# A change to a kernel

A Trainium2 kernel in raw Bass. Each change is traced through the code before it is run; then its result is given, and at the end why.

## The inputs

From the reference program:

~~~python
D_MODEL = 1024
BATCH = 1
SEQ = 256
DEPTH = 2
GRID_W = 64
CTX_LEN = 256
N_MIXERS = 2
N_MAMBA = (DEPTH + 1) // 2
N_HYENA = DEPTH // 2
DEEPNORM_ALPHA = (2 * DEPTH) ** 0.25
DEEPNORM_BETA = (8 * DEPTH) ** -0.25
LN_EPS = 1e-5
RMS_EPS = 1e-5
SSM_INNER = 2 * D_MODEL
SSM_HEAD_DIM = 64
SSM_HEADS = SSM_INNER // SSM_HEAD_DIM
SSM_GROUPS = 4
SSM_STATE = 128
SSM_CHUNK = 128
SSM_CONV = 3
SSM_CONV_DIM = SSM_INNER + 2 * SSM_GROUPS * SSM_STATE
SSM_IN_DIM = SSM_INNER + SSM_CONV_DIM + 2 * SSM_HEADS
HYENA_ORDER = 2
HYENA_SHORT = 3
HYENA_EMB = 33
HYENA_FF = 64
HYENA_INNER_MLPS = 2
HYENA_STEEP_DECAY = 0.3
HYENA_GENTLE_DECAY = 1.5
HYENA_TARGET = 1e-2
HYENA_NORM_EPS = 1e-6
PEER_HEADS = 8
PEER_NKEYS = 128
PEER_EXPERTS = PEER_NKEYS * PEER_NKEYS
PEER_DK = 256
PEER_TOPK = 16
PEER_BLOCK = 128
kernel_name = 'hybrid_ssd_hyena_peer_dit'
~~~

The reference program's inputs, by name, type and shape:

~~~text
x: float32 [1, 256, 1024]
c: float32 [1, 1024]
ctx: float32 [1, 256, 1024]
c_ctx: float32 [1024]
ada_w: float32 [2, 1024, 6144]
ada_b: float32 [2, 6144]
ln_g: float32 [2, 2, 1024]
ln_b: float32 [2, 2, 1024]
m_w_in: float32 [1, 1024, 5184]
m_conv_w: float32 [1, 3, 3, 3072]
m_conv_b: float32 [1, 3072]
m_a_log: float32 [1, 2, 32]
m_dt_bias: float32 [1, 2, 32]
m_d: float32 [1, 32]
m_norm_w: float32 [1, 2048]
m_w_out: float32 [1, 2048, 1024]
h_w_in: float32 [1, 1024, 3072]
h_conv_w: float32 [1, 3, 3072]
h_conv_b: float32 [1, 3072]
h_f_w1: float32 [1, 33, 64]
h_f_b1: float32 [1, 64]
h_f_w2: float32 [1, 2, 64, 64]
h_f_b2: float32 [1, 2, 64]
h_f_w3: float32 [1, 64, 4096]
h_freq: float32 [1, 64]
h_bias: float32 [1, 2, 1024]
h_w_out: float32 [1, 1024, 1024]
p_wq: float32 [2, 1024, 2048]
p_k1: float32 [2, 8, 128, 128]
p_k2: float32 [2, 8, 128, 128]
p_u: float32 [2, 16384, 1024]
p_v: float32 [2, 16384, 1024]
~~~

## The kernel

This version passes the check below. Parts that the changes do not touch are left out, as marked.

~~~python
import math
from contextlib import ExitStack
import concourse.bass as bass
from concourse import mybir
F32 = mybir.dt.float32
F32R = mybir.dt.float32r
U32 = mybir.dt.uint32
ACT = mybir.ActivationFunctionType
ALU = mybir.AluOpType
AX = mybir.AxisListType
P = 128
D = 1024
KD = D // P
T = 256
# ... lines 15 to 17 left out
DEPTH = 2
ALPHA = (2 * DEPTH) ** 0.25
EPS = 1e-5
INNER = 2 * D
# ... lines 22 to 29 left out
PARTS = 6
ADA_FIRST = (KD + 2, 0)
FRONT_PARTS = 3
ADA_TILES = PARTS * KD
FRONT_ROWS = 3
Z_DOTS = (2,) * 8
# ... lines 36 to 52 left out
BY_TILE = (2, 3)
NROW = 2 * PH
BLK = 256
RING = 4
HYENA_RING = 5
# ... lines 58 to 64 stand in the diff
UVR = 8
DIAG = 8
LOWEST = -3.0e38
V_CW, V_CB, V_NW = 0, 216, 240
V_HCW, V_HCB, V_HB, V_C, V_AB = 256, 328, 352, 368, 384
V_LAG = V_AB + DEPTH * ADA_TILES
V_LNG = V_LAG + TT
V_LNB = V_LNG + 2 * DEPTH * KD
V_COLS = V_LNB + 2 * DEPTH * KD
# ... lines 74 to 78 left out
SPECTRA = ((0, 256, 0), (P, 256, 0), (1024, P, 1), (512 + P, 256, 1), (1280, P, 0))
(DC_F0, DC_F1, DC_F2, DC_B1, DC_B0, DC_B3, DC_IF2, DC_IF3, DC_IB2, DC_IB3, DC_TF2, DC_TB3) = range(12)
class BankPlan:
# ... lines 82 to 84 left out
    def use(self, key, bank):
        assert key not in self.where, key
        self.where[key] = (bank, self.count[bank], 0)
        self.count[bank] += 1
    def loop(self, rounds, uses):
        per = [sum(b == bank for _, b in uses) for bank in range(8)]
        seen = [0] * 8
        for key, bank in uses:
            assert key not in self.where, key
# ... lines 94 to 100 left out
class Ring:
    def __init__(self, buffers, loaded):
        self.buffers, self.loaded = buffers, loaded
        self.blocks, self.done = [], []
    def add(self, block, done):
        self.blocks.append(block)
        self.done.append(done)
        return self, len(self.blocks) - 1
# ... lines 109 to 112 left out
        self.sem, self.n = sem, 0
# ... lines 114 to 121 left out
def build_in(nc, A, out, ctx):
    sems = {}
    def sem(name):
        if name not in sems:
            sems[name] = ctx.enter_context(nc.semaphore(name))
        return sems[name]
    def sb(scope, name, shape, dt=F32):
        return scope.enter_context(nc.sbuf_tensor(name, shape, dt))
    cst = sb(ctx, "constants", [P, 7, P])
    vec = sb(ctx, "channel_vectors", [P, V_COLS])
    xres = sb(ctx, "x_residual", [P, TT, D])
    wring = [sb(ctx, f"weight_block{s}", [P, 2048]) for s in range(RING)]
    lnb = sb(ctx, "ln_gain_bias", [P, 2, D])
    gate = [sb(ctx, f"gate{j}", [P, D]) for j in range(2)]
    s_col = sb(ctx, "silu_c_columns", [P, KD, 2])
    silu_and_products = sb(ctx, "silu_c_row_and_products", [P, 2 * D])
    s_row, dotj = (silu_and_products[:, j * D:(j + 1) * D] for j in range(2))
    ada = [sb(ctx, f"modulation_columns{l}", [P, PARTS, KD]) for l in range(DEPTH)]
# ... lines 140 to 144 left out
    ps = [banks[:, b, :] for b in range(8)]
# ... lines 146 to 148 left out
    with ExitStack() as s:
# ... lines 150 to 178 left out
        with ExitStack() as x:
            sb(x, "first_x_tokens_", [P, 2, INNER])
            out_w = [sb(x, f"out_weights{j}", [P, 2, D]) for j in range(2)]
            uT = sb(x, "output_input_T", [P, TT, INNER // P, P])
            out_w += [sb(x, f"out_weights{j}", [P, 2, D]) for j in range(2, 6)]
# ... lines 184 to 195 left out
    skip = [gate[0][:, j * GW:(j + 1) * GW] for j in range(2)]
# ... lines 197 to 203 left out
    front_parts = [gate[p // 2][0:2, (p % 2) * 512:(p % 2) * 512 + (512, 512, 256)[p]] for p in range(FRONT_PARTS)]
    c_rows = [s_row[:, :], work[:, 3072:4096]]
    zs = [work[:, j * 512:(j + 1) * 512] for j in range(2)]
    diagonal0 = [work[:, (1 + j) * D:(2 + j) * D] for j in range(2)]
# ... lines 208 to 217 left out
    gate.append(sb(ctx, "gate2", [P, D]))
    with ExitStack() as s:
        tT = sb(s, "t_T", [P, KD, T])
        qT = [sb(s, f"q_T{j}", [P, 2, T]) for j in range(2)]
        prod = sb(s, "dot_products", [P, D])
        dg = [sb(s, f"weight_diagonal{j}", [P, P]) for j in range(DIAG)]
        sc = sb(s, "scores", [P, PH, TT, 2, NK])
        uv = [sb(s, "expert_rows0", [P, 2 * D])]
# ... lines 226 to 246 left out
        uv += [sb(s, f"expert_rows{j}", [P, 2 * D]) for j in (1, 2)]
        fc = sb(s, "filter_constants", [P, 2 * D])
        last_rows = sb(s, f"expert_rows{UVR - 1}", [P, 2 * D])
        uv += [sb(s, f"expert_rows{j}", [P, 2 * D]) for j in range(3, UVR - 1)] + [last_rows]
# ... lines 251 to 259 left out
    dcy = [qT[t][:, :, :].rearrange("p a t -> p (a t)") for t in range(TT)]
    with ExitStack() as s:
        hhT = sb(s, "hyena_input_T", [P, KD, T])
        hub = [sb(s, f"hyena_conv_in{j}", [P, 2, T]) for j in range(2)]
        hc = sb(s, "hyena_constants", [P, H_COLS])
# ... lines 265 to 271 stand in the diff
        Yf = sb(s, "spectrum_product", [P, 4, D])
        hring += [sb(s, f"hyena_weight_block{j}", [P, 2048]) for j in (3, 4)]
# ... lines 274 to 279 stand in the diff
    def query_half(h):
        return (dotj, gate[2][:, :])[h].rearrange("p (k c) -> p k c", k=4)
    def spectrum(o, i, c):
        if i == 4:
            return gate[2 * o][:, c]
        n = 4 * o + i
        return wring[n // 2][:, (n % 2) * D + c.start:(n % 2) * D + c.stop]
    plan = BankPlan()
    full = [sem(f"bank{b}_full") for b in range(8)]
    read = [sem(f"bank{b}_read") for b in range(8)]
    def plan_peer(l):
# ... lines 291 to 320 left out
        if l == 0:
            for m in range(PIECES):
                for t in range(TT):
                    for side in range(2):
                        plan.use(("hflt", m, t, side), 4 + side)
# ... lines 326 to 360 left out
    for h in range(2):
        plan.use(("gate", 0, 0, h), 4 + h)
# ... lines 363 to 366 left out
    for h in range(2):
        plan.use(("gate", 0, 1, h), 2 + h)
# ... lines 369 to 371 left out
    for t in range(TT):
        for j in range(2):
            plan.use(("hhT", t, j), 2 + 2 * t + j)
# ... lines 375 to 384 left out
    for i, b in enumerate(HYENA_BLOCKS):
        plan.use(("hu", b), 6 + i % 2)
# ... lines 387 to 391 left out
            plan_inv(0, i - 7)
        if i == 8:
            for h in range(2):
                plan.use(("gate", 1, 0, h), 2 + h)
# ... lines 396 to 402 stand in the diff
    weight_ring = Ring(wring, [sem(f"weight_block{s}_loaded") for s in range(RING)])
    query_rings = [Ring([w], [sem(f"query_block{b}_loaded")]) for b, w in ((4, late_scores), (5, fc), (6, silu_and_products))]
    hyena_ring = Ring(hring, [sem(f"hyena_weight_block{s}_loaded") for s in range(HYENA_RING)])
    def columns(name, b):
        return A[name][b].rearrange("p (k c) -> p k c", k=KD)
    def rows(name, b):
        return A[name][b].rearrange("p (k c) -> p k c", k=2)
    place = {}
# ... lines 411 to 415 left out
    def by_bank(key):
        b, n = plan(key)
        return full[b], n + 1
    def stage(name, b0, aps, done, ring=weight_ring):
        for n, ap in enumerate(aps):
            place[name, b0 + n] = ring.add(ap, done(b0 + n))
    def split_done(name, n):
        return sem("weights_lo"), SPLIT[name] + 2 * (n + 1)
    ada_dots = [4 * FRONT_ROWS]
    def stage_ada(l, b0, b1, ring=weight_ring):
        for b in range(b0, b1):
            ada_dots[0] += 2
            place[f"ada{l}_rows", b] = ring.add(rows(f"ada_rows{l}", b), (sem("modulation_rows_used"), ada_dots[0]))
    stage("ada0", 0, [A["ada_shift"][n].rearrange("p (k c) -> p k c", k=4) for n in range(4)] + [columns("ada_scale", 0)],
          lambda n: by_bank(("ada0", n // 2)) if n in (1, 3, 4) else by_count())
    for n in range(XBC_CT // 2):
        stage("xbc", n, [columns("m_in_blocks", INNER // BLK + CONV_TILES[2 * n] // 2)], lambda n: split_done("xbc", n))
        if 1 <= n < 5:
            stage_ada(1, n - 1, n)
        elif 6 <= n < 8:
            stage_ada(0, FRONT_ROWS + n - 6, FRONT_ROWS + n - 5)
    stage_ada(0, FRONT_ROWS + 2, FRONT_ROWS + 4)
    staged = FRONT_ROWS + 4
    for b in range(8):
        stage("z", b, [columns("m_in_blocks", b)], lambda n: by_bank(("z", n)))
        upto = FRONT_ROWS + 4 + sum(Z_DOTS[:b + 1]) // 2
        stage_ada(0, staged, upto)
        staged = upto
    stage_ada(0, staged, staged + 4)
    stage_ada(1, 4, 8)
    late_queries = [(0, r) for r in BY_TILE]
    def stage_queries(l):
        for b in range(8):
            if (l, b) == (0, HALVED):
                continue
            ring = query_rings[b - 4] if b == 4 or l and 4 < b < 7 else weight_ring
            stage(("wq", l), b, [columns(f"wq_blocks{l}", b)], lambda n: by_bank((f"q{n}", l, 1) if n <= 1 else ("q", l, n, 1) if (l, n) in late_queries else ("q", l, n)), ring)
    stage_queries(0)
# ... lines 454 to 463 stand in the diff
    def phase_end(eng, n):
        eng.drain().then_inc(phase, 1)
        eng.wait_ge(phase, 5 * n)
    def wait_read(eng, key, i=0):
# ... lines 468 to 482 left out
    def half_block(name, q):
        ring, n = place[name, q // 2]
        w = ring.buffers[ring.slot(n)[0]]
        return w[:, :].rearrange("p (k c) -> p k c", k=KD)[:, :, (q % 2) * P:(q % 2 + 1) * P]
    def block_in(eng, at):
        ring, n = at
        slot, loaded = ring.slot(n)
        eng.wait_ge(ring.loaded[slot], loaded)
        return ring.buffers[slot]
# ... lines 492 to 502 left out
    def _(sp):
# ... lines 504 to 508 left out
        def weights(n0, n1, ring=weight_ring):
            for n in range(n0, n1):
                if n >= len(ring.buffers):
                    sp.wait_ge(*ring.done[n - len(ring.buffers)])
                slot = ring.slot(n)[0]
                k = ring.blocks[n].shape[1]
                dst = ring.buffers[slot][:, :].rearrange("p (k c) -> p k c", k=k)
                sp.dma_start(dst, ring.blocks[n]).then_inc(ring.loaded[slot], 16)
        def at(*key):
            return place[key][1]
# ... lines 519 to 526 left out
        def front(b):
            sp.dma_start(front_rows[b], rows("ada_rows0", b)).then_inc(sem(f"front_rows{b}_in"), 16)
# ... lines 529 to 533 left out
        weights(0, 2)
        front(1)
        weights(2, 4)
        front(2)
        weights(4, 6)
# ... lines 539 to 542 left out
        weights(6, 7)
# ... lines 544 to 546 left out
        weights(7, at("ada0_rows", FRONT_ROWS + 2))
# ... lines 548 to 557 left out
        weights(at("ada0_rows", FRONT_ROWS + 2), at("z", 0))
        sp.wait_ge(sem("x_weighted_first_used"), 2)
        ln_rows(0, 0)
        weights(at("z", 0), at("z", 2) + 1)
        wait_full(sp, ("S2", 1, GROUPS - 1))
        for b in (4, 5):
            sp.dma_start(out_w[b], rows("m_out_blocks", b)).then_inc(sem(f"out_weights{b}_in"), 16)
        sp.wait_ge(sem("scan_mixed"), 1)
        for b in range(OUT_BLOCKS):
            if b not in (4, 5):
                sp.dma_start(out_w[b], rows("m_out_blocks", b)).then_inc(sem(f"out_weights{b}_in"), 16)
            if b + 3 < 8:
                weights(at("z", b + 2) + 1, at("z", b + 3) + 1)
        sp.wait_ge(sem("sine"), 3)
        sp.dma_start(hdram, hid[:, 0, :]).then_inc(sem("hidden_stored"), 16)
        weights(at("z", 7) + 1, at("ada1_rows", 6))
# ... lines 574 to 577 left out
        weights(at("ada1_rows", 6), at(("wq", 0), 3) + 1)
        for h in range(2):
            wait_full(sp, ("gate", 0, 1, h))
        weights(0, 1, query_rings[0])
# ... lines 582 to 588 left out
        weights(at(("wq", 0), HALVED + 1), at(("wq", 0), 7) + 1)
        wait_full(sp, ("q", 0, HALVED))
        for side in range(2):
            sp.dma_start(hidden[side * HY_FF:(side + 1) * HY_FF, :], hdram).then_inc(sem("filter_in"), 16)
# ... lines 593 to 607 left out
        sp.wait_ge(uv_loaded[slot], landed)
        for j in range(HYENA_RING):
            sp.wait_ge(sem("combined"), n - UVR + 1 + j + 1)
            weights(j, j + 1, hyena_ring)
# ... lines 612 to 624 stand in the diff
        ln_row(1)
        for t in range(TT):
            for h in range(2):
                sp.wait_ge(sem("out_halves"), 2 * t + h + 1)
# ... lines 629 to 631 left out
    def _(pe):
        mm = nc.tensor.matmul
        def begin(key, i=0):
            b, n = plan(key, i)
            pe.wait_ge(read[b], n)
            return b
        def filter_network(j):
            b = begin(("hid", j))
            if j == 0:
                pe.wait_ge(sem("filter_network_in"), 112)
                last = mm(ps[b][0:HY_FF, 0:T], fw1, feat, start=True, stop=True)
            else:
                pe.wait_ge(sem("sine"), j)
                last = mm(ps[b][0:HY_FF, 0:T], fw2[:, j - 1, :], hid[:, 0, :], start=True, stop=True)
            last.then_inc(full[b], 1)
        def gate_rows(l, j):
            pe.wait_ge(sem("gate_diagonals"), 2 * l + j + 1)
            diagonals = gdiag[:, :] if l else diagonal0[j]
            for h in range(2):
                b = begin(("gate", l, j, h))
                mm(ps[b][:, :], cst[:, C_ONE, :], diagonals[:, h * 512:(h + 1) * 512], start=True, stop=True).then_inc(full[b], 1)
        pe.wait_ge(sem("ones_row_set"), 1)
        for row in range(2):
            pe.wait_ge(sem("silu_c_rows"), row + 1)
            for h in range(2):
                b = begin(("c_row", row, h))
                mm(ps[b][:, :], ones_row, lnb[0:1, row, h * 512:(h + 1) * 512], start=True, stop=True).then_inc(full[b], 1)
# ... lines 659 to 669 left out
        for p in range(FRONT_PARTS):
            b = begin(("ada0", p))
            n = front_parts[p].shape[1]
            for k in range(KD):
                w = block_in(pe, place["ada0", 2 * p + (k // 4 if p < 2 else 0)])
                j = k % 4 if p < 2 else k
                last = mm(ps[b][0:2, 0:n], s_col[:, k, :], w[:, j * n:(j + 1) * n], start=(k == 0), stop=(k == KD - 1))
# ... lines 677 to 683 left out
        def step_rows():
            pe.wait_ge(sem("dt_weights_lo"), 1)
            b = begin("dt_rows")
            for k in range(KD):
                for n, (lhs, rhs) in enumerate(((dthi, hThi), (dthi, hTlo), (dtlo, hThi))):
                    last = mm(ps[b][0:2 * HEADS, :], lhs[:, k, :], rhs[:, k, :], start=(k + n == 0), stop=(k == KD - 1 and n == 2))
# ... lines 690 to 697 left out
        def decay_sums():
# ... lines 699 to 705 left out
            ]):
                for j, (m, c, h) in enumerate(terms):
                    last = mm(ps[b][:, n * HEADS:(n + 1) * HEADS], cst[:, m, :], a_t[:, c, h],
                              start=(j == 0), stop=(j == len(terms) - 1))
            last.then_inc(full[b], 1)
        def running_sums():
            pe.wait_ge(sem("a_twice"), 1)
            b = begin("sums")
            for n in range(4):
                last = mm(ps[b][0:2 * HEADS, n * P:(n + 1) * P], a_twice[:, n, :, :].rearrange("p s h -> p (s h)"), cst[:, (C_LE, C_GE)[n % 2], :], start=True, stop=True)
# ... lines 716 to 724 left out
        for q in range(XBC_CT):
# ... lines 726 to 728 left out
            for k in range(KD):
                if q == 0:
                    pe.wait_ge(sem("mixer_input_lo"), k + 1)
                for n, (lhs, rhs) in enumerate(((whi, hThi), (whi, hTlo), (wlo, hThi))):
                    last = mm(ps[b][:, c0:2 * T], lhs[q % 2][:, k, :], rhs[:, k, c0:2 * T], start=(k + n == 0), stop=(k == KD - 1 and n == 2))
# ... lines 734 to 736 left out
            elif q == 3:
                step_columns()
            elif q == 12:
                decay_sums()
            elif q == 14:
# ... lines 742 to 785 left out
        for i in range(2 * GROUPS):
# ... lines 787 to 796 left out
            mm(ps[b][:, 0:P], bcT[:, g, c * P:(c + 1) * P], ct_, start=True, stop=True).then_inc(full[b], 1)
            for d in range(2):
# ... lines 799 to 802 left out
                mm(ps[b][:, :], ct_, st, start=True, stop=True).then_inc(full[b], 1)
# ... lines 804 to 869 left out
        def first_half_scores(l, a):
# ... lines 871 to 874 left out
            mm(ps[b][:, a * P:(a + 1) * P], qT[0][:, a, 0:P], kT[:, PH * a, :], start=True, stop=True).then_inc(full[b], 1)
# ... lines 876 to 901 left out
        def peer(l):
# ... lines 903 to 924 left out
            def tile_scores(r, t):
                wait_read(pe, ("q", l, r, t))
                b = begin(("sc", l, r, t))
                for a in range(2):
                    last = mm(ps[b][:, a * P:(a + 1) * P], qT[r % 2][:, a, t * P:(t + 1) * P], kT[:, PH * a + r, :], start=True, stop=True)
                last.then_inc(full[b], 1)
            def scores(r):
                wait_read(pe, ("q", l, r))
                b = begin(("sc", l, r))
                for t in range(TT):
                    for a in range(2):
                        last = mm(ps[b][:, (2 * t + a) * P:(2 * t + a + 1) * P], qT[r % 2][:, a, t * P:(t + 1) * P], kT[:, PH * a + r, :],
                                  start=True, stop=True)
                last.then_inc(full[b], 1)
            def combine(s_, k):
# ... lines 940 to 942 left out
                for h in range(2):
# ... lines 944 to 946 left out
                    last = mm(ps[b][:, :], dg[n % DIAG][:, :], uv[slot][:, D + h * 512:D + (h + 1) * 512],
# ... lines 948 to 953 left out
            def ln_broadcast(j):
                pe.wait_ge(sem("ln_row_in"), 32 * (l + 1))
                for i in (2 * j, 2 * j + 1):
                    b = begin(("ln_row", l, i))
                    mm(ps[b][:, :], cst[0:1, C_ONE, :], lnb[0:1, i // 2, (i % 2) * 512:(i % 2 + 1) * 512], start=True, stop=True).then_inc(full[b], 1)
            def filter_products(m, second, k):
                if not second and k in (1, 8):
# ... lines 961 to 964 left out
                    for side in range(2):
                        b = begin(("hflt", m, t, side))
                        f = slice(side * HY_FF, (side + 1) * HY_FF)
                        mm(ps[b][:, :], hidden[f, t * P:(t + 1) * P], w3[f, :, :], start=True, stop=True).then_inc(full[b], 1)
                elif not second and k == 14:
                    pe.wait_ge(sem("filter_squares"), m + 1)
                    b = begin(("hnorm", m))
                    for j, w in enumerate((FC_WS, FC_W1, FC_WD, FC_W1)):
                        last = mm(ps[b][:, :], fc[:, w:w + P], sqr[:, j, :], start=(j == 0), stop=(j == 3))
                    last.then_inc(full[b], 1)
                elif second and k in (1, 3, 7, 9, 11):
                    i = k // 2 if k < 4 else k // 2 - 1
                    col, step_, side = SPECTRA[i]
                    b = begin(("hspec", m, i))
                    for t in range(TT):
                        last = mm(ps[b][:, :], fc[:, col + t * step_:col + t * step_ + P], sd[:, side, t, :],
# ... lines 981 to 985 left out
            for s_ in range(PSTEPS):
# ... lines 987 to 990 left out
                for k in range(TOPK):
# ... lines 992 to 1004 left out
                    elif r < PH and k in chunks:
                        n = chunks.index(k)
                        queries(r, n // 2, 4 * (n % 2), 4 * (n % 2) + 4)
                    elif r < PH and k == chunks[-1] + 2:
# ... lines 1009 to 1045 left out
        def hyena_tile(n, t):
            w = block_in(pe, place["hin", n])
            b = plan(("hu", n))[0] if t else begin(("hu", n))
            for c in range(2):
                for k in range(KD):
                    if n == HYENA_BLOCKS[0] and c == 0 and k % 4 == 0:
                        wait_read(pe, ("hhT", t, k // 4))
                    last = mm(ps[b][:, c * T + t * P:c * T + (t + 1) * P], w[:, k * BLK + c * P:k * BLK + (c + 1) * P], hhT[:, k, t * P:(t + 1) * P],
                              start=(k == 0), stop=(k == KD - 1))
            if t == TT - 1:
                last.then_inc(full[b], 1)
        for n in HYENA_BLOCKS[0:EARLY_BLOCKS]:
            hyena_tile(n, 0)
# ... lines 1059 to 1072 stand in the diff
                b = begin(("vtok", o, j))
                for t in range(TT):
                    for c in range(2):
# ... lines 1076 to 1087 stand in the diff
                    b = begin(("vs", o, n, part))
                    mm(ps[b][:, :], hc[:, col:col + P], vtok[:, part ^ f, h * 512:(h + 1) * 512], start=True, stop=True).then_inc(full[b], 1)
        def inverse(o, h):
            pe.wait_ge(sem("spectrum_done"), 8 * o + 4 * (h + 1))
            for c2 in (2 * h, 2 * h + 1):
                b = begin(("inv", o, c2))
                for c in range(2):
                    for side, pair_ in enumerate(((0, 3), (1, 2))):
                        at_ = c * T + side * P
                        for k in pair_:
                            last = mm(ps[b][:, at_:at_ + P], Yf[:, k, (2 * c2 + c) * P:(2 * c2 + c + 1) * P],
                                      hc[:, H_INV + k * P:H_INV + (k + 1) * P], start=(k == pair_[0]), stop=(k == pair_[1]))
                last.then_inc(full[b], 1)
        for n in HYENA_BLOCKS[EARLY_BLOCKS:5]:
            hyena_block(n)
        signal_tokens(0, 0)
        hyena_block(1)
        signal_spectrum(0, 0)
        hyena_block(2)
        signal_tokens(0, 1)
        signal_spectrum(0, 1)
        hyena_block(3)
        inverse(0, 0)
        hyena_block(4)
        inverse(0, 1)
        gate_rows(1, 0)
# ... lines 1114 to 1123 stand in the diff
            for k in range(k0, k1):
                if t == 0:
                    pe.wait_ge(sem("order_done"), 8 + k + 1)
                w = block_in(pe, place["hout", k // 2])
                for h in range(2):
                    key = ("hout", 2 * t + h)
                    b = begin(key) if k == 0 else plan(key)[0]
                    last = mm(ps[b][:, :], hv[:, k, t * P:(t + 1) * P], w[:, (k % 2) * D + h * 512:(k % 2) * D + (h + 1) * 512],
                              start=(k == 0), stop=(k == KD - 1))
# ... lines 1133 to 1140 stand in the diff
        first_queries(1, 0, 1, 0, 4)
        first_half_scores(1, 0)
        first_queries(1, 0, 1, 4, KD)
        hyena_out(1, 4, 5)
        first_half_scores(1, 1)
        hyena_out(1, 5, KD)
# ... lines 1147 to 1151 left out
    def _(pool):
        def peer(l):
            for s_ in range(PSTEPS):
                for k in range(TOPK):
                    if s_ == 0 and k == 0:
                        pool.wait_ge(sem("first_experts_chosen"), l + 1)
                    elif k == (8 if s_ == 0 else 0):
# ... lines 1159 to 1162 left out
                    elif n < UVR - 2:
# ... lines 1164 to 1171 left out
        wait_full(pool, ("hout", 3))
        peer(1)
    @block.scalar
    def _(act):
# ... lines 1176 to 1196 left out
        def gate_copy(l, j):
            for h in range(2):
                copy_out(("gate", l, j, h), gate[j + l * j][:, h * 512:(h + 1) * 512])
        def weights_hi(name, hi, q, used):
            j = len(hi)
            block_in(act, place[name, q // 2])
# ... lines 1203 to 1229 left out
        for q in range(XBC_CT + 2):
# ... lines 1231 to 1233 left out
            elif q == 5:
                step_exponential()
            elif q == 8:
                act.wait_ge(sem("dt_plus_one"), 1)
                f(dtw[:, 3, :], dtw[:, 2, :], ACT.Ln).then_inc(sem("dt_log"), 1)
            elif q == 13:
# ... lines 1240 to 1242 left out
            elif q == 12:
# ... lines 1244 to 1247 left out
            elif q == 16:
                copy_out("sums", sums, lambda b: b[0:2 * HEADS, :])
            elif q == XBC_CT:
# ... lines 1251 to 1353 left out
        def ln_root(l, j, t):
            act.wait_ge(sem("ln_variance"), TT * (2 * l + j) + t + 1)
            f(small[:, t, 15:16], small[:, t, 14:15], ACT.Sqrt).then_inc(sem("ln_root"), 1)
        ln_root(0, 0, 0)
        def peer(l):
# ... lines 1359 to 1420 left out
            def filter_squares(m):
# ... lines 1422 to 1426 left out
                for side in range(2):
                    for t in range(TT):
                        last = f(sqr[:, 2 * side + t, :], sd[:, side, t, :], ACT.Square)
# ... lines 1430 to 1440 left out
            if l:
                ln_root(l, 0, 1)
            for s_ in range(PSTEPS):
                for k, width in turns(s_):
# ... lines 1445 to 1459 left out
                    if l == 0 and s_ == 0 and k == 2:
                        ln_root(0, 0, 1)
# ... lines 1462 to 1474 left out
                    if l == 0 and s_ >= PH:
# ... lines 1476 to 1478 left out
                        if k == 0 and second:
                            if m == 0:
                                ln_root(l, 1, 0)
                            norm_root(m)
                    if l and s_ == PH + 1 and k == 0:
                        ln_root(l, 1, 0)
# ... lines 1485 to 1493 left out
        ln_root(0, 1, 1)
        def hyena_block(i):
            n = HYENA_BLOCKS[i]
            b = wait_full(act, ("hu", n))
            for c in range(2):
                ct = 2 * n + c
                f(hyena_u(ct), ps[b][:, c * T:(c + 1) * T], ACT.Identity, scale=vec[:, V_HCW + 24 + ct:V_HCW + 24 + ct + 1],
                  bias=vec[:, V_HCB + ct:V_HCB + ct + 1])
            if i >= 2:
                act.wait_ge(sem("hyena_conv"), i - 1)
            copy_out(("hu", n), hub[i % 2][:, :, :].rearrange("p a b -> p (a b)"))
        def signal_tokens(o, h):
            for j in (2 * h, 2 * h + 1):
                copy_out(("vtok", o, j), vtok[:, :, j * 2 * P:(j + 1) * 2 * P], lambda b: b[:, :].rearrange("p (t c) -> p t c", t=TT))
        for i in range(5):
            hyena_block(i)
        signal_tokens(0, 0)
        for i in (5, 6):
            hyena_block(i)
        signal_tokens(0, 1)
        for i in (7, 8):
            hyena_block(i)
        gate_copy(1, 0)
        hyena_block(9)
        signal_tokens(1, 0)
# ... lines 1519 to 1526 stand in the diff
    def _(dve):
        step = Chain(sem("vector_steps"))
        V = nc.vector
        tt, ts, stt = V.tensor_tensor, V.tensor_scalar, V.scalar_tensor_tensor
        def after(n):
            dve.wait_ge(step.sem, n)
        def bc(ap, n, width):
            return ap.unsqueeze(2).to_broadcast([P, n, width])
        ada_dots_done = [0]
        def modulation_dot(l, m, row=0):
            b, half_ = divmod(m - ADA_FIRST[l], 2)
# ... lines 1538 to 1543 stand in the diff
                for h in range(2):
                    wait_read(dve, ("c_row", row, h))
            if ada_dots_done[0]:
                dve.wait_ge(sem("modulation_rows_used"), ada_dots_done[0])
            o = ada_c if row else ada[l]
            stt(dotj[:, :], weights_, 1.0, c_rows[row], ALU.mult, ALU.mult,
                accum_out=o[:, m // KD, m % KD:m % KD + 1]).then_inc(sem("modulation_rows_used"), 1)
            ada_dots_done[0] += 1
        def modulation_bias(l, part):
            dve.wait_ge(sem("modulation_rows_used"), ada_dots_done[0])
            o = V_AB + l * ADA_TILES + part * KD
            after(step(stt(ada[l][:, part, :], ada[l][:, part, :], 1.0 if part in (1, 4) else 0.0, vec[:, o:o + KD], ALU.add, ALU.add)))
        def fold_gain(l, pair):
            o = KD * (2 * l + pair - 1)
            shift, scale = ada[l][:, 3 * pair, :], ada[l][:, 3 * pair + 1, :]
            after(step(tt(folded[:, :], scale, vec[:, V_LNB + o:V_LNB + o + KD], ALU.mult)))
            step(tt(shift, shift, folded[:, :], ALU.add))
            after(step(tt(scale, scale, vec[:, V_LNG + o:V_LNG + o + KD], ALU.mult)))
        def gate_diagonal(l, j):
            dve.wait_ge(sem("modulation_rows_used"), ada_dots_done[0])
            diagonals = gdiag[:, :] if l else diagonal0[j]
            if l and j:
                wait_full(dve, ("gate", 1, 0, 1))
            tt(diagonals.rearrange("p (k c) -> p k c", k=KD), ident.unsqueeze(1).to_broadcast([P, KD, P]),
               ada[l][:, GATES[j], :].unsqueeze(2).to_broadcast([P, KD, P]), ALU.mult).then_inc(sem("gate_diagonals"), 1)
# ... lines 1569 to 1594 left out
        for b in range(FRONT_ROWS):
            for row in range(2):
                for m in range(ADA_FIRST[0] + 2 * b, ADA_FIRST[0] + 2 * b + 2):
                    modulation_dot(0, m, row)
# ... lines 1599 to 1605 left out
        dve.wait_ge(sem("modulation_rows_used"), ada_dots_done[0])
# ... lines 1607 to 1839 left out
        def ln_stats(l, j, t, keys):
            if t == 0:
                if l + j == 0:
                    dve.wait_ge(sem("x_in"), 16)
                for h in range(2):
                    wait_read(dve, ("gate", l, j, h))
# ... lines 1846 to 1859 left out
        def ln_part(l, h):
            b = wait_full(dve, ("peer_out", l, h))
            c = slice(h * 512, (h + 1) * 512)
            tt(lnt[:, h, :], ps[b][:, :], gate[1 + l][:, c], ALU.mult).then_inc(read[b], 1)
# ... lines 1864 to 1875 left out
        def ln_norm(l, j, t):
            dve.wait_ge(sem("ln_root"), TT * (2 * l + j) + t + 1)
# ... lines 1878 to 1886 left out
        def ln_last(t):
            ln_rows(1, 1)
            n = step(stt(xres[:, t, :], xres[:, t, :], small[:, t, 12:13], lnb[:, 0, :], ALU.subtract, ALU.mult))
            dve.wait_ge(sem("ln_root"), TT * 3 + t + 1)
# ... lines 1891 to 1903 left out
        def peer(l, keys):
# ... lines 1905 to 1953 left out
            def choose_first():
# ... lines 1955 to 1960 left out
                for h in range(2):
# ... lines 1962 to 1974 left out
                    for a in range(2):
                        part = each[:, 8 * a:8 * a + 8, :]
# ... lines 1977 to 1991 left out
            def filter_sides(m, t):
# ... lines 1993 to 1998 left out
                for side in range(2):
                    b = wait_full(dve, ("hflt", m, t, side))
                    tt(lnt[:, side, :], ps[b][:, :], dcy[t], ALU.mult).then_inc(read[b], 1)
                for side in range(2):
                    wait_read(dve, ("hflt", m, t, side))
# ... lines 2004 to 2031 left out
            for s_ in range(PSTEPS):
# ... lines 2033 to 2039 left out
                for k, width in turns(s_):
# ... lines 2041 to 2051 left out
                    elif l and s_ == 0 and 1 <= n < 5:
                        for piece in range(2):
                            choose(1, 2 * (n - 1) + piece)
                    elif s_ == 1 and n < 4:
                        for piece in range(2):
                            choose(2, 2 * n + piece)
                    elif 0 < s_ < PH and n < 4:
                        choose(s_ + 1, 4 + n)
                    elif 0 < s_ < PH - 1:
                        choose(s_ + 2, n - 4)
                    elif s_ == PH - 1:
                        for piece in range(2):
                            choose(s_ + 2, 2 * (n - 4) + piece)
                    elif s_ >= PH and s_ + 2 < PSTEPS:
# ... lines 2066 to 2071 left out
                    if l == 0 and s_ == PSTEPS - 2 and k == 2:
                        for part in range(2):
                            modulation_bias(1, part)
                        fold_gain(1, 0)
                    if s_ == PH and k == 2:
                        for h in range(2):
                            wait_read(dve, ("gate", l, 1, h))
# ... lines 2079 to 2094 left out
        modulate_tile(("hhT",), hhT, 1, 0, 0)
# ... lines 2096 to 2098 left out
        modulate_tile(("hhT",), hhT, 1, 0, 1)
        dots1 = [2 * KD]
        def hyena_block(i):
            m = HYENA_BLOCKS[i]
            wait_read(dve, ("hu", m))
            for c in range(2):
                ct = 2 * m + c
                u, o = hub[i % 2][:, c, :], hyena_u(ct)
                def tap(j):
                    return vec[:, V_HCW + 24 * j + ct:V_HCW + 24 * j + ct + 1]
                n = step(stt(o[:, 1:T], u[:, 0:T - 1], tap(0), o[:, 1:T], ALU.mult, ALU.add))
                after(n)
                last = stt(o[:, 0:T - 1], u[:, 1:T], tap(2), o[:, 0:T - 1], ALU.mult, ALU.add)
            last.then_inc(sem("hyena_conv"), 1)
            for _ in range(HYENA_DOTS[i]):
                modulation_dot(1, dots1[0])
                dots1[0] += 1
        def fold_signal(o, h):
            for j in (2 * h, 2 * h + 1):
                if o == 0:
                    dve.wait_ge(sem("hyena_conv"), j + 1)
# ... lines 2120 to 2126 left out
        def spectrum_products(o, h):
            for n in (2 * h, 2 * h + 1):
                fr = n % 2
                c = slice(h * 512, (h + 1) * 512)
                if o + n:
                    dve.wait_ge(sem("spectrum_done"), 8 * o + 2 * n)
                b0 = wait_full(dve, ("vs", o, n, 0))
                b1 = wait_full(dve, ("vs", o, n, 1))
                fa, fb, fg = spectrum(o, fr, c), spectrum(o, 2 + fr, c), spectrum(o, 4 if fr == 0 else 1, c)
                step(tt(ytm[:, 0, :], ps[b0][:, :], fa, ALU.mult))
                tt(ytm[:, 2, :], ps[b0][:, :], fb, ALU.mult).then_inc(read[b0], 1)
                k = step(tt(ytm[:, 1, :], ps[b1][:, :], fb, ALU.mult))
                tt(ytm[:, 3, :], ps[b1][:, :], fg, ALU.mult).then_inc(read[b1], 1)
                after(k)
                tt(Yf[:, fr, c], ytm[:, 0, :], ytm[:, 1, :], ALU.subtract).then_inc(sem("spectrum_done"), 1)
                wait_read(dve, ("vs", o, n, 0))
                wait_read(dve, ("vs", o, n, 1))
                tt(Yf[:, 2 + fr, c], ytm[:, 2, :], ytm[:, 3, :], ALU.add).then_inc(sem("spectrum_done"), 1)
# ... lines 2145 to 2162 left out
        for i in range(6):
            hyena_block(i)
# ... lines 2165 to 2168 left out
            if i == 4:
                modulation_bias(1, 2)
                gate_diagonal(1, 0)
        spectrum_products(0, 0)
        hyena_block(6)
        spectrum_products(0, 1)
        hyena_block(7)
        order_gate(0, 0)
        fold_signal(1, 0)
        hyena_block(8)
# ... lines 2179 to 2194 stand in the diff
        ln_stats(1, 1, 1, [("peer_out", 1, j) for j in range(4)])
        ln_last(1)
def filter_tables(np):
    tok, frq = np.arange(T), np.concatenate([np.arange(0, T, 2), np.arange(1, T, 2)])
# ... lines 2199 to 2220 left out
def shape_constants(np):
# ... lines 2222 to 2239 left out
    rates = np.abs(np.linspace(math.log(1e-2) / 1.5, math.log(1e-2) / 0.3, D, dtype=f32))
# ... lines 2241 to 2254 left out
def column_blocks(np, w):
    return np.ascontiguousarray(w.reshape(KD, P, -1, BLK).transpose(2, 1, 0, 3)).reshape(-1, P, KD * BLK)
# ... lines 2257 to 2261 left out
def kernel(**inputs):
# ... lines 2263 to 2273 left out
    for l in range(DEPTH):
        given[f"ada_rows{l}"] = row_blocks(np, given["ada_w"][l].T[ADA_FIRST[l] * P:])
        given[f"wq_blocks{l}"] = column_blocks(np, given["p_wq"][l])
    given["ada_shift"] = np.ascontiguousarray(given["ada_w"][0][:, 0:D].reshape(2, 4, P, 2, 512).transpose(3, 0, 2, 1, 4)).reshape(4, P, 4 * 512)
    given["ada_scale"] = column_blocks(np, given["ada_w"][0][:, D:ADA_FIRST[0] * P])
# ... lines 2279 to 2281 left out
    given["h_out_blocks"] = row_blocks(np, given["h_w_out"][0])
# ... lines 2283 to 2288 left out
    for l in range(DEPTH):
        given[f"p_uv{l}"] = np.concatenate([u[l], v[l]], axis=1)
    keys = np.concatenate([given.pop("p_k1"), given.pop("p_k2")], axis=1)
    given["p_keys_T"] = np.ascontiguousarray(keys.transpose(0, 3, 1, 2)).reshape(DEPTH, P, NROW * NK)
    for name, a in given.items():
        arrays[f"in_{name}"] = a
        aps[name] = nc.dram_tensor(f"in_{name}", a.shape, mybir.dt.from_np(a.dtype), kind="ExternalInput").ap()
    out = nc.dram_tensor("out_x", (1, T, D), F32, kind="ExternalOutput").ap()
# ... lines 2297 to 2299 left out
~~~

## The check

Each version is built for the chip and then run in the instruction-level simulator with its race detector on. The run must end, and the outputs must be finite and agree with the reference within bounds. A version can fail by a data race, a semaphore race, a deadlock, NaN or inf, wrong values, a read of memory that it has not written, or a refusal by the build. The simulator fills memory that was never written with NaN and refuses most reads of bytes that still belong to an earlier tile.

## Change 1, to the kernel above

~~~diff
--- before.py
+++ after.py
@@ -58,7 +58,9 @@
 SPLIT = {"xbc": 0}
 EARLY_BLOCKS = 2
 HYENA_BLOCKS = (8, 9, 10, 11, 0, 1, 2, 3, 4, 5, 6, 7)
-HYENA_DOTS = (2, 2, 2, 2, 3, 3, 3, 3, 3, 3, 3, 3)
+HYENA_DOTS = (2, 2, 2, 2, 5, 3, 3, 3, 3, 3, 0, 0)
+HYENA_STAGED = (1, 2, 2, 3, 4, 6, 8, 10, 11, 13, 14, 14)
+HELD_ROWS = 22
 PSTEPS = TT * PH
 UNITS = PSTEPS * TOPK
 PAIR = 2
@@ -265,7 +267,7 @@
         gdiag = sb(s, "gate_diagonals", [P, D])
         hx = sb(s, "hyena_x_T", [P, 2 * KD, T])
         hring = [sb(s, "hyena_weight_block0", [P, 2048])]
-        sb(s, "hyena_gap", [P, 1280])
+        gap = sb(s, "hyena_gap", [P, 1280])
         vtok = sb(s, "hyena_v_tokens", [P, TT, D])
         ytm = sb(s, "spectrum_tmp", [P, 4, 512])
         hring += [sb(s, f"hyena_weight_block{j}", [P, 2048]) for j in (1, 2)]
@@ -274,6 +276,7 @@
         hv = sb(s, "hyena_v_T", [P, KD, T])
         hsd = sb(s, "hyena_folded_T", [P, KD, T])
         hyf, hyt = (lnt[:, j, :].rearrange("p (c t) -> p c t", c=2) for j in range(2))
+    held_rows = (gate[1][:, :], gap[:, 0:D])
     def hyena_u(ct):
         return hx[:, ct, :] if ct < 2 * KD else hv[:, ct - 2 * KD, :]
     hdram = nc.dram_tensor("hidden_scratch", [HY_FF, T], F32).ap()
@@ -396,7 +399,7 @@
     plan_inv(1, 0)
     plan_inv(1, 1)
     for h in range(2):
-        plan.use(("gate", 1, 1, h), 4 + h)
+        plan.use(("gate", 1, 1, h), 2 + h)
     for j in range(4):
         plan.use(("hout", j), (6, 7, 0, 1)[j])
     plan_peer(1)
@@ -454,10 +457,13 @@
     staged = 8
     for i, b in enumerate(HYENA_BLOCKS):
         stage("hin", b, [columns("h_in_blocks", b)], lambda n: by_bank(("hu", n)), hyena_ring)
-        upto = 8 + (sum(HYENA_DOTS[:i + 1]) + 1) // 2
-        stage_ada(1, staged, upto, hyena_ring)
-        staged = upto
-    stage("hout", 0, [rows("h_out_blocks", b) for b in range(4)], lambda n: by_bank(("hout", 3)), hyena_ring)
+        stage_ada(1, staged, 8 + HYENA_STAGED[i], hyena_ring)
+        staged = 8 + HYENA_STAGED[i]
+    stage("hout", 0, [rows("h_out_blocks", b) for b in range(2)], lambda n: by_bank(("hout", 3)), hyena_ring)
+    assert staged == HELD_ROWS
+    ada_dots[0] += 2
+    stage_ada(1, HELD_ROWS + 1, HELD_ROWS + 2, hyena_ring)
+    stage("hout", 2, [rows("h_out_blocks", b) for b in range(2, 4)], lambda n: by_bank(("hout", 3)), hyena_ring)
     stage_queries(1)
     uv_loaded = [sem(f"expert_rows{j}_loaded") for j in range(UVR)]
     phase = sem("phase_ended")
@@ -612,13 +618,18 @@
         phase_end(sp, 1)
         weights(HYENA_RING, 8, hyena_ring)
         sp.dma_start(hc[:], A["hyena_constants"]).then_inc(sem("hyena_in"), 16)
-        weights(8, len(hyena_ring.blocks), hyena_ring)
+        weights(8, at("hin", HYENA_BLOCKS[8]), hyena_ring)
+        sp.wait_ge(sem("hyena_conv"), 1)
+        for j in range(2):
+            sp.dma_start(held_rows[j], rows("ada_rows1", HELD_ROWS)[:, j, :]).then_inc(sem("held_rows_in"), 16)
+        weights(at("hin", HYENA_BLOCKS[8]), len(hyena_ring.blocks), hyena_ring)
         ln_rows(1, 0)
         sp.wait_ge(sem("spectrum_done"), 8 * ORDER)
         weights(at(("wq", 1), 0), at(("wq", 1), 3) + 1)
         wait_full(sp, ("hout", 1))
         keys(1)
         weights(1, 2, query_rings[0])
+        sp.wait_ge(sem("gate_diagonals"), 2 * DEPTH)
         for ring in query_rings[1:]:
             weights(0, 1, ring)
         weights(at(("wq", 1), 7), at(("wq", 1), 7) + 1)
@@ -1059,14 +1070,17 @@
         hyena_transposes(1)
         for n in HYENA_BLOCKS[0:EARLY_BLOCKS]:
             hyena_tile(n, 1)
+        def hyena_half(n, c):
+            w = block_in(pe, place["hin", n])
+            b = plan(("hu", n))[0] if c else begin(("hu", n))
+            for k in range(KD):
+                last = mm(ps[b][:, c * T:(c + 1) * T], w[:, k * BLK + c * P:k * BLK + (c + 1) * P], hhT[:, k, :],
+                          start=(k == 0), stop=(k == KD - 1))
+            if c:
+                last.then_inc(full[b], 1)
         def hyena_block(n):
-            w = block_in(pe, place["hin", n])
-            b = begin(("hu", n))
             for c in range(2):
-                for k in range(KD):
-                    last = mm(ps[b][:, c * T:(c + 1) * T], w[:, k * BLK + c * P:k * BLK + (c + 1) * P], hhT[:, k, :],
-                              start=(k == 0), stop=(k == KD - 1))
-            last.then_inc(full[b], 1)
+                hyena_half(n, c)
         def signal_tokens(o, h):
             for j in (2 * h, 2 * h + 1):
                 pe.wait_ge(sem("signal_folded"), 2 * o + h + 1)
@@ -1076,12 +1090,12 @@
                         last = nc.tensor.transpose(ps[b][:, (2 * t + c) * P:(2 * t + c + 1) * P],
                                                    hsd[:, 2 * j + c, t * P:(t + 1) * P], ident)
                 last.then_inc(full[b], 1)
-        def signal_spectrum(o, h):
+        def signal_spectrum(o, h, sides=(0, 1)):
             if o + h == 0:
                 pe.wait_ge(sem("hyena_in"), 16)
             for j in (2 * h, 2 * h + 1):
                 wait_read(pe, ("vtok", o, j))
-            for n in (2 * h, 2 * h + 1):
+            for n in (2 * h + side for side in sides):
                 f = n % 2
                 for part in range(2):
                     col = H_FWD + (2 * part + f) * P
@@ -1114,10 +1128,12 @@
         hyena_block(5)
         signal_tokens(1, 0)
         hyena_block(6)
+        signal_tokens(1, 1)
         signal_spectrum(1, 0)
-        signal_tokens(1, 1)
-        hyena_block(7)
-        signal_spectrum(1, 1)
+        hyena_half(7, 0)
+        signal_spectrum(1, 1, (0,))
+        hyena_half(7, 1)
+        signal_spectrum(1, 1, (1,))
         inverse(1, 0)
         inverse(1, 1)
         def hyena_out(t, k0, k1):
@@ -1133,8 +1149,8 @@
                     if k == KD - 1:
                         last.then_inc(full[b], 1)
         hyena_out(0, 0, KD)
+        hyena_out(1, 0, 2)
         gate_rows(1, 1)
-        hyena_out(1, 0, 2)
         tile_transposes(1, 0)
         hyena_out(1, 2, 4)
         first_queries(1, 0, 0, 0, KD)
@@ -1519,8 +1535,8 @@
         hyena_block(10)
         signal_tokens(1, 1)
         hyena_block(11)
+        ln_root(1, 0, 0)
         gate_copy(1, 1)
-        ln_root(1, 0, 0)
         peer(1)
         ln_root(1, 1, 1)
     @block.vector
@@ -1538,6 +1554,9 @@
             if l == 0 and b < FRONT_ROWS:
                 dve.wait_ge(sem(f"front_rows{b}_in"), 16)
                 weights_ = front_rows[b][:, half_, :]
+            elif (l, b) == (1, HELD_ROWS):
+                dve.wait_ge(sem("held_rows_in"), 32)
+                weights_ = held_rows[half_]
             else:
                 weights_ = block_in(dve, place[f"ada{l}_rows", b])[:, half_ * D:(half_ + 1) * D]
             if ada_dots_done[0] in (0, 2):
@@ -2179,16 +2198,19 @@
         order_gate(0, 1)
         fold_signal(1, 1)
         hyena_block(9)
+        for part in (3, 4):
+            modulation_bias(1, part)
+        fold_gain(1, 1)
         hyena_block(10)
         spectrum_products(1, 0)
+        spectrum_products(1, 1)
         hyena_block(11)
-        spectrum_products(1, 1)
         order_gate(1, 0)
         order_gate(1, 1)
-        for part in range(3, PARTS):
-            modulation_bias(1, part)
+        for m in range(2 * HELD_ROWS, ADA_TILES):
+            modulation_dot(1, m)
+        modulation_bias(1, 5)
         gate_diagonal(1, 1)
-        fold_gain(1, 1)
         ln_stats(1, 0, 0, [("hout", j) for j in range(4)])
         ln_norm(1, 0, 0)
         peer(1, [("hout", j) for j in range(4)])
~~~

### Trace

1. The hunks in order.
- Constants: `HYENA_DOTS` is redistributed; `HYENA_STAGED` and `HELD_ROWS = 22` are new.
- `hyena_gap` gets the name `gap`, same size. `held_rows` is `gate[1]` and `gap[:, 0:D]`.
- Plan: `("gate",1,1,h)` moves from banks 4,5 to 2,3.
- Staging: row blocks follow the table; row 22 leaves the ring; row 23 sits between `hout` 1 and 2.
- SP: ring load split at `hin` 4, wait `hyena_conv` >= 1, two held loads, wait `gate_diagonals` >= 4.
- PE: `hyena_half`, `sides`, reordered tail; `gate_rows(1,1)` after `hyena_out(1,0,2)`.
- ACT: `ln_root(1,0,0)` before `gate_copy(1,1)`.
- DVE: held branch in `modulation_dot`; biases, fold, spectra and last dots moved.

2. Dot counts. `dots1` starts at 16. The table sums to 8+5+15 = 28, so block 9 ends at 44 = 2*22. The final loop does m = 44..47, so all 48 tiles occur once. With `ADA_FIRST[1] = 0`, m = 44, 45 are row block 22 and m = 46, 47 are block 23. Staged rows are 8..21, the assert holds at 22, and `ada_dots[0] += 2` counts the held pair. Staging order equals dot order, so the `modulation_rows_used` thresholds still match.

3. Ring numbering: 0 hin8, 1 r8, 2 hin9, 3 r9, 4 hin10, 5 hin11, 6 r10, 7 hin0, 8 r11, 9 hin1, 10 r12, 11 r13, 12 hin2, 13 r14, 14 r15, 15 hin3, 16 r16, 17 r17, 18 hin4, 19 r18, 20 hin5, 21 r19, 22 r20, 23 hin6, 24 r21, 25 hin7, 26 hout0, 27 hout1, 28 r23, 29 hout2, 30 hout3. Load n waits for the user of n-5.

4. Does a DVE dot wait for a load that waits for DVE?
- i=4 uses m 24..28, up to r14 (13), which needs r11 used (i=3). Load 12 before it needs hin0, whose copy DVE has already awaited.
- i=6 uses m 32..34, up to r17 (17), which needs hin2, the block i=6 itself, matmuls finished.
- i=7 uses up to r18 (19), which needs r15, used at i=5.
- i=8 uses up to r20 (22), which needs r17; its second dot is m=35 at i=7.
- i=9 uses r21 (24), which needs r18 (i=7); load 23 needs hin4 (i=8).
- m=46 needs load 28, which needs hin6.

No cycle.

5. PE side: hin6 (23) sits behind load 22, which needs m=35; DVE reaches that at i=7. hin7 (25) needs hin5. hout2 (29) needs r21 used in i=9; hout3 (30) needs hin7. `hyena_out(0,0,KD)` therefore gets all four blocks without any held dot. Block 28 sits in slot 3 at count 96, and nothing overwrites it in the ring.

6. Held loads: is `gate[1]` free? `ln_part(0,h)` reads `gate[1 + l]`, and for l=1 it is `gate[2]`. `gate_copy(1,j)` writes `gate[0]` and `gate[2]`; `spectrum` reads `gate[2 * o]`. The printed readers precede `hyena_conv` 1 in DVE order, and that increment comes behind waits. `held_rows_in` counts two DMAs, and the read waits for 32, the full sum; this fits the Trainium skill's DMA page, where only the full count says that all data landed.

7. `gap` is 1280 wide and D = 1024 fits. Its address is shared with expert-phase state. Earlier users lie behind `phase_end(sp, 1)`, where every engine drains, and behind `hyena_conv` 1. Which expert buffers lie there is in left-out lines. Later writers: DVE comes after its own dots; ACT's `peer(1)` follows `gate_copy(1,1)`, hence `gate_diagonals` 4; Pool waits for `("hout",3)`, which PE completes after `gate_rows(1,1)`. The SP loads `keys(1)` and `query_rings[0]` come before the new wait; the placement of `kT` and `late_scores` is left out. A 2048-column `late_scores` could not fit in `gap` alone, but an overlap cannot be excluded on the page.

8. `silu_and_products` is the destination of `query_rings[2]`, while the late dots read `s_row` and write `dotj`. SP now waits `gate_diagonals` >= 4. The fourth increment belongs to `gate_diagonal(1,1)`, which first executes `dve.wait_ge(sem("modulation_rows_used"), ada_dots_done[0])`. That orders the load behind all the dots. The wait hangs nothing: DVE gets there with no query block 5, 6 or 7.

9. Bias order: parts 3 and 4 cover m 24..39, and 44 is reached before them. Part 5 covers 40..47 and follows the last loop. `fold_gain(1,1)` touches parts 3 and 4 only. `gate_diagonal(1,0)` needs part 2, m 16..23, done by i=3. `gdiag` is rewritten only after `("gate",1,0,1)` is full.

10. Gate banks 2,3: the plan places them after `plan_inv(1,1)` and before `plan_peer(1)`. PE issues them after the inverses and before `tile_transposes(1,0)`; only `hout` (6,7,0,1) comes between, on other banks. The per-bank order agrees. Sharing with a reader is guarded by `read[b]` in `begin`.

11. PE token order: `signal_tokens(1,1)` now precedes `signal_spectrum(1,0)`, with the `vtok` and `vs` bank plans unedited and left out. If both shared a bank and the plan had them in the old order, `begin` would wait for a read of an unissued use. Banks 6,7 belong to `hu`; nothing printed shows `vtok` and `vs` sharing. As to data, ACT writes `vtok` columns 512..1023 after the full of `vtok(1,2)`, which PE raises after the old `signal_spectrum(0,1)` reads; h=0 columns are separate.

12. Half blocks: `hyena_half(7,0)` claims the bank and `hyena_half(7,1)` fills the other 256 columns and increments once. The second `start` clears bits over the bank, as the PSUM page says, but the first half is already complete and its data stay. `vs` matmuls in between go elsewhere.

13. Cross-engine tail. DVE `spectrum_products(1,1)` precedes `hyena_block(11)`. `vs(1,3)` needs `hyena_half(7,1)`, which needs hin7 and the bank-7 read of block i=9, both available. ACT block 11 needs `hyena_conv` 10, set at i=9. `Yf` half 1 is rewritten after `order_gate(0,1)`.

14. With no dots after block 11, does `order_gate` read `hyena_u` stale? Its body is left out. Channels of block 7 should concern only the second half, after `order_gate(1,0)` has run; the exact waits are unseen, so no fault is established.

15. ACT: `ln_root(1,0,0)` needs `ln_variance`, which needs the `hout` banks of tile 0 and the `("gate",1,0,h)` reads, not gate (1,1). The reorder closes no loop. `gate[2]` is written after PE has the diagonals, which follow all spectrum reads.

16. Weighing: no printed line produces a failure. The riskiest new access is the late dots on `silu_and_products` and `held_rows` against SP's reloads. The first is closed by `sp.wait_ge(sem("gate_diagonals"), 2 * DEPTH)`. Left open are the address overlap of `gap` with the earlier SP loads and the unseen `vtok`/`vs` banks. The forecast is a pass.

Verdict before the run: it passes the check (chance of passing: 80 in 100).

### Result

The version passed the check. It also gave the right result on a Trainium2 chip.

## Why change 1 passed

A near version failed with a data race:

~~~text
RaceCondition: Single-core race (core 0)
WRITE(silu_c_row_and_products) without proper synchronization with prior op READ(silu_c_row_and_products) which is DVE instruction #1696, but this WRITE is only synchronized with DVE instructions through #1692. The current op is SDMA packets on HWDGE queue of SP (qSPDynamicHW) engines 0,1,2,3,4,5,6,7,8,9,10,11,12,13,14,15 (#150 on engine 0).
[cut]
~~~

From that version to this one:

~~~diff
--- before.py
+++ after.py
@@ -630,4 +630,5 @@
         keys(1)
         weights(1, 2, query_rings[0])
+        sp.wait_ge(sem("gate_diagonals"), 2 * DEPTH)
         for ring in query_rings[1:]:
             weights(0, 1, ring)
~~~

The four dots for tiles 44..47 now run after `order_gate(1, 1)`. Each reads `s_row` and writes `dotj`, the two halves of `silu_and_products`. That buffer is also the destination of the last ring in `query_rings`, which SP loads in `for ring in query_rings[1:]`.

In the old order the last dots ran inside `hyena_block(11)`, ahead of the order gates. PE's `hyena_out` waits for `order_done`, so SP's `wait_full(sp, ("hout", 1))` covered those dots too. The move takes the last four out from under that cover.

The new line `sp.wait_ge(sem("gate_diagonals"), 2 * DEPTH)` restores it. The fourth increment comes from `gate_diagonal(1, 1)`, which first waits on `modulation_rows_used` for every dot.

The near version differs by this one line. Its message names an SP DMA write to `silu_and_products` against the read by DVE #1696, synchronized only through #1692. Likely #1696 is one of the late dots and #1692 lies in the order-gate work behind the `hout` chain; the message gives only ids. The deciding rule, that a DMA write needs a wait reaching past the last read of its bytes by another engine, comes from the code and the message.

The trace in hindsight. The forecast was right. Step 8 decided it: it named the late dots on `s_row` and `dotj`, the SP reload, and the wait that closes them, which is the race of the near version. Recounted: 8+5+15 = 28 dots, 44 reached at i=9, ring entries 0 to 30, slot 3 at count 96 for row block 23. Step 7 (what else lies at the address of `gap`), step 11 (banks of `vtok` and `vs`) and step 14 (the body of `order_gate`, with a guess about which channels it reads) rested on left-out lines. The pass settles these doubts for the simulator, and the correct result on the chip agrees with it.

To carry over. When reads of a buffer move later on one engine, find each DMA that reloads the buffer and check that its wait reaches past the moved reads; a wait on another engine's result may cover only work before them.
